# A change to a kernel

A Trainium2 kernel in raw Bass. Each change is traced through the code before it is run; then its result is given, and at the end why.

## The inputs

From the reference program:

~~~python
D_MODEL = 1024
BATCH = 1
SEQ = 256
DEPTH = 2
CHUNK = 64
N_META = 16
N_PAD = CHUNK - N_META
N_MIXERS = 2
RMS_EPS = 1e-6
L2_EPS = 1e-6
GDN_QK_HEADS = 8
GDN_V_HEADS = 16
GDN_HEAD_DIM = 128
GDN_CONV = 4
GDN_KEY_DIM = GDN_QK_HEADS * GDN_HEAD_DIM
GDN_VAL_DIM = GDN_V_HEADS * GDN_HEAD_DIM
GDN_QKV_DIM = 2 * GDN_KEY_DIM + GDN_VAL_DIM
GDN_IN = GDN_QKV_DIM + GDN_VAL_DIM + 2 * GDN_V_HEADS
ML_HEADS = 4
ML_QK_DIM = 128
ML_V_DIM = 256
ML_GATE_CAP = 15.0
ML_QK_TOT = ML_HEADS * ML_QK_DIM
ML_V_TOT = ML_HEADS * ML_V_DIM
ML_IN = 2 * ML_QK_TOT + 2 * ML_V_TOT + 2 * ML_HEADS
FFN_DIM = 2816
FFN_CONV = 3
N_GDN_LAYERS = (DEPTH + 1) // 2
N_ML_LAYERS = DEPTH // 2
CONV_WIDTH = 512
CONV_K = 3
SWA_HEADS = 8
SWA_KV_HEADS = 2
SWA_HEAD_DIM = 64
WINDOW = 128
SWA_BLOCK = 128
GLA_HEADS = 4
GLA_DK = 64
GLA_DV = 128
GLA_GATE_RANK = 16
GLA_GATE_TAU = 16.0
GLA_CHUNK = 64
MLA_HEADS = 4
MLA_Q_RANK = 256
MLA_KV_RANK = 128
MLA_NOPE = 64
MLA_ROPE = 32
MLA_V = 128
MLA_BLOCK = 128
def setup_inputs(seed=0):
    out = dict(first_inputs(seed))
    for name, value in second_inputs(seed + 1).items():
        if name != "x":
            out[name + "_2"] = value
    return out
def setup_inputs(seed=0):
    import zlib
    import numpy as np
    out = dict(_drawn_inputs(seed))
    spreads = {}
    factors = {'ev_sinks_2': 8.0,
     'od_gla_w_gate_2': 3.784,
     'od_gla_b_gate_2': 8.0,
     'od_gla_norm_g_2': 8.0,
     'od_mla_q_norm_g_2': 8.0,
     'od_mla_kv_norm_g_2': 8.0}
    for name, (base, spread) in spreads.items():
        noise = np.random.default_rng([zlib.crc32(name.encode()), seed]).standard_normal(out[name].shape)
        drawn = base * np.exp(spread * noise) if base else spread * noise
        out[name] = __import__('jax').numpy.asarray(drawn.astype(out[name].dtype))
    for name, factor in factors.items():
        out[name] = (out[name] * factor).astype(out[name].dtype)
    return out
~~~

## The kernel

This version passes the check below. Parts that the changes do not touch are left out, as marked.

~~~python
from contextlib import ExitStack
import numpy as np
import concourse.bass as bass
from concourse import mybir
from concourse.alu_op_type import AluOpType as ALU
F32 = mybir.dt.float32
F32R = mybir.dt.float32r
ACT = mybir.ActivationFunctionType
AX = mybir.AxisListType.X
P = 128
D = 1024
KC = D // P
N_META, SEQ = 16, 256
T1 = N_META + SEQ
# ... lines 15 to 18 left out
GK, GV, GD = 8, 16, 128
CHUNKS = ((0, T1 % P), (T1 % P, P), (T1 % P + P, P))
NCH, HEAD_T = len(CHUNKS), T1 % P
LEVELS = [1 << s for s in range(1, HEAD_T.bit_length() - 1)]
NF = NCH - 1
GROWS = 48
MH, MV = 4, 256
# ... lines 26 to 36 left out
WORK = 6720
# ... lines 38 to 46 left out
    def mark(self, name):
        self.seen += 1
        base, turns = self.loop or (0, 1)
        self.table[name] = (base, self.seen, turns)
        return self.sem, 1
    def repeat(self, turns):
        return _Repeat(self, turns)
    def at(self, name, i=None):
        if not self.counted and name not in self.table:
            return self.sem, 1
        base, seen, turns = self.table[name]
        per_turn = self.table.get(("per turn", base), 0)
        if i is None:
            return self.sem, base + (turns - 1) * per_turn + seen
        return self.sem, i * per_turn + (base + seen)
# ... lines 62 to 73 left out
PARAMS = [
# ... lines 75 to 78 left out
    ("gdn_gates", KC * GROWS), ("gla_w", 256),
# ... lines 80 to 85 left out
CONSTS = [
    ("ident", 128), ("ones", 128), ("upto", 128), ("neg_chunk", P), ("levels", len(LEVELS) * P), ("level0_t", P),
    ("later", P), ("until", P), ("spread", P), ("khead", GK), ("parity", 2), ("strip", 63), ("pick", 16), ("qsum", GROWS),
# ... lines 89 to 105 left out
def constants():
# ... lines 107 to 109 left out
    put("ident", np.eye(P, dtype=np.float32))
    put("ones", np.ones((P, P), np.float32))
    put("upto", (r <= q).astype(np.float32))
# ... lines 113 to 118 left out
    block = r // HEAD_T == q // HEAD_T
    put("later", (block & (r > q)).astype(np.float32))
    put("until", (block & (r <= q)).astype(np.float32))
    put("spread", (r[:HEAD_T] == q % HEAD_T).astype(np.float32))
    put("khead", (r // HEAD_T == np.arange(GK)[None]).astype(np.float32))
    put("parity", (r // HEAD_T % 2 == np.arange(2)[None]).astype(np.float32))
    put("strip", np.broadcast_to(np.isin(np.arange(63), (15, 47)), (P, 63)).astype(np.float32))
    put("pick", np.where(np.isin(r[:GROWS] - np.arange(16)[None], (0, 32)), 1.0, 0.0).astype(np.float32))
    cols = np.arange(GROWS)[None]
    put("qsum", np.where((cols % 32 < GV) & (cols % 32 // 2 == r[:GK]), GD * GD * RMS_EPS, 0.0).astype(np.float32))
# ... lines 129 to 132 left out
    cos, sin = np.ones((96, T2), np.float32), np.zeros((96, T2), np.float32)
# ... lines 134 to 144 left out
def lay_out(a):
# ... lines 146 to 203 left out
    zero = np.zeros(GV, np.float32)
# ... lines 205 to 210 left out
    put("gdn_gates", gates.reshape(KC, P, GROWS).transpose(1, 0, 2).reshape(P, -1))
# ... lines 212 to 223 left out
def build(nc, stream, params, consts, mla, hs_in, out, table):
    ctx = ExitStack()
    def sb(name, shape):
        return ctx.enter_context(nc.sbuf_tensor(name, shape, F32))
    def sem(name):
        return ctx.enter_context(nc.semaphore(name))
    def shared(name, shape, other, other_shape):
        with nc.sbuf_tensor(name, shape, F32) as first:
            pass
        return first, ctx.enter_context(nc.sbuf_tensor(other, other_shape, F32R))
# ... lines 234 to 242 left out
    rs, rsr = shared("rs", [P, 2, T1], "rsr", [P, 2, T1])
    egr = ctx.enter_context(nc.sbuf_tensor("egr", [P, T1], F32R))
    pickr = ctx.enter_context(nc.sbuf_tensor("pickr", [P, 16], F32R))
# ... lines 246 to 248 left out
    tabs = sb("tabs", [P, NCH * GROWS + 6 * NCH * GV])
# ... lines 250 to 252 left out
    work = sb("work", [P, WORK])
    bank = [ctx.enter_context(nc.psum_tensor(f"bank{i}", [P, 512], F32)) for i in range(8)]
    def pv(name, k=0, n=1, rows=P):
        lo = AT[name][0] + k
        return par[0:rows, lo:lo + n]
    def cn(name, rows=P, lo=0, cols=None):
        a, b = CAT[name]
        return con[0:rows, a + lo:a + lo + cols if cols else b]
    ones, ident = cn("ones"), cn("ident")
    PLAIN = range(FIRST_BLOCK["gdn_in"] + 2 * GK + GV + AHEAD, FIRST_BLOCK["gdn_out"])
# ... lines 263 to 276 left out
    def S(phase, engine):
        key = f"{phase}_{engine}"
        if key not in steps:
            steps[key] = Steps(sem(key), table, key)
        return steps[key]
# ... lines 282 to 321 left out
    def split_all(engine, split, phase, lo=0, count=None):
# ... lines 323 to 338 left out
        mm = nc.tensor.matmul
# ... lines 340 to 398 left out
        def rows(k, i=None, ms=range(8), done=True):
# ... lines 400 to 428 left out
    def pe_sum(pe, name, g, src, T):
        pe.wait_ge(bank_free, g + 1)
        for m in range(KC):
            pe.wait_ge(*S("norm", "act").at(f"{name}_{m}"))
            last = nc.tensor.matmul(bank[g % 8][:, 0:T], ones, src(m), start=(m == 0), stop=(m == KC - 1))
        last.then_inc(*S("norm", "pe").mark(name))
    def act_scale(act, name, g, dst, T, count, eps, lo=0, meanwhile=lambda: None):
# ... lines 436 to 440 left out
    def first_pe(pe, name, g):
        own = head_v[:, 0:P]
        pe.wait_ge(*S("init", "pool").at("ones"))
# ... lines 444 to 494 left out
    def keep_clock(pe, g, n, lo=0, t=0):
# ... lines 496 to 498 left out
    def sums_pe(pe, name, src, g, parts, T, lo=0):
        for m, first, last_one in parts:
# ... lines 501 to 504 left out
            last = nc.tensor.matmul(bank[g % 8][:, lo:T], ones, ap, start=first, stop=last_one)
# ... lines 506 to 508 left out
        lo = POST_FIRST[name]
# ... lines 510 to 516 left out
        lo = POST_FIRST[name]
# ... lines 518 to 526 left out
        v, lo = S("norm", "dve"), POST_FIRST[name]
# ... lines 528 to 553 left out
    def pair_sum(dve, name, m, T, lo=0):
# ... lines 555 to 557 left out
    def four_sum(dve, name, m, T, lo=0):
# ... lines 559 to 562 left out
    def fours_in_wave(pe, name, g, T, lo=0):
# ... lines 564 to 616 left out
    def conv_first(steps_, tag, tiles, taps, a, lo=0):
# ... lines 618 to 622 left out
    def conv_rest(dve, steps_, first, tag, tiles, i, taps, lo=0):
# ... lines 624 to 691 left out
        st, a_, b0 = S("ffn", "dve"), S("ffn", "act"), FIRST_BLOCK[f"up{f}"]
# ... lines 693 to 750 left out
    at = lambda ap, c: ap[:, CHUNKS[c][0]:CHUNKS[c][0] + CHUNKS[c][1]]
    wk = lambda lo, n: work[:, lo:lo + n]
    flat = lambda ap: ap.rearrange("p a b -> p (a b)")
    over = lambda ap, n: ap.unsqueeze(1).to_broadcast([ap.shape[0], n, ap.shape[1]])
    alone = lambda ap, n: ap.unsqueeze(2).to_broadcast([ap.shape[0], ap.shape[1], n])
    pairs_of = lambda ap, n: ap.rearrange("p (a t) -> p a t", t=n)
    FULL = slice(HEAD_T, T1)
    NB = GV * NF
    row_x, row_t = work[0:GROWS, 0:T1], work[0:GROWS, T1:2 * T1]
    eg_row, rk_row = work[0:GROWS, 4096:4096 + T1], work[0:GROWS, 4096 + T1:4096 + 2 * T1]
    ssq_row = work[0:GK, 6400:6400 + T1]
    o_row = work[0:GROWS, 6000:6000 + T1]
# ... lines 763 to 779 left out
    el0 = tabs[:, NCH * GROWS + 5 * NCH * GV:NCH * GROWS + 5 * NCH * GV + 2]
# ... lines 781 to 783 left out
    state = pairs_of(flat(xf[:, :, :])[:, 0:GV * P], P)
    qd_pair = lambda k: pairs_of(flat(xf[:, :, :])[:, 2048 + k % 4 * 512:2560 + k % 4 * 512], 256)
    d_buf, v_buf = ([flat(mix[:, :, :])[:, 768 * s + 256 * i:768 * s + 256 * i + 256] for i in range(3)] for s in range(2))
    vd_buf = [flat(mix[:, :, :])[:, 1536 + 256 * i:1792 + 256 * i] for i in range(2)]
    o_sq = [wk(4096 + T1 * i, T1) for i in range(7)]
    tok = tabs[:, 0:NCH * GROWS].rearrange("p (c r) -> p c r", r=GROWS)
    G_tok, bias, el, eG, gt = (tabs[:, NCH * GROWS + n * NCH * GV:NCH * GROWS + (n + 1) * NCH * GV] for n in range(5))
# ... lines 791 to 797 stand in the diff
    ORDER = [(k, c) for g in range(2) for c in (1, 2) for k in range(4 * g, 4 * g + 4)]
    NSTEP = len(ORDER)
    B_OUT = (2, 3, 4, 5, 6, 7, 0, 1)
    B_Y64 = ((2, 5), (7, 1))
    def gates_pe(pe, name, g, cols, base, width, T, rhs, ready):
        w = pv(base, 0, KC * width).rearrange("p (k n) -> p k n", k=KC)
        for n, (lo, m) in enumerate(cols):
# ... lines 805 to 810 left out
    def gdn_gates_act(act):
        g, a_ = G["gdn_g"], S("gdn", "act")
        A = nc.scalar.activation
        rows = lambda name: pv(name, rows=GROWS)
        act.wait_ge(*S("gates", "pe").at("gdn0"))
        A(row_x, bank[g % 8][0:GROWS, 0:T1], ACT.Identity, bias=rows("gdn_dt"), scale=rows("gdn_sign")).then_inc(bank_free, 1)
        act.wait_ge(bank_free, 8 + g + 1)
        A(row_t, row_x, ACT.Abs).then_inc(*a_.mark("abs"))
        A(rows("gdn_a_log"), rows("gdn_a_log"), ACT.Exp).then_inc(*a_.mark("ea"))
        act.wait_ge(*a_.at("abs"))
        A(row_t, row_t, ACT.Exp, scale=-1.0).then_inc(*a_.mark("e"))
        act.wait_ge(*a_.at("e"))
# ... lines 823 to 829 stand in the diff
        nc.vector.scalar_tensor_tensor(row_t, row_x, 0.0, row_t, ALU.max, ALU.add).then_inc(*v.mark("sp"))
        dve.wait_ge(*v.at("sp"))
        nc.vector.tensor_scalar(row_t, row_t, pv("gdn_a_log", rows=GROWS), -1.0, ALU.mult, ALU.mult).then_inc(*v.mark("rows"))
# ... lines 833 to 838 stand in the diff
            nc.gpsimd.tensor_tensor(dst, big[:, t, :], big[:, t, :], ALU.mult).then_inc(*pl.mark(f"sq{t}"))
    def gdn_in_tiles(j, i):
        lo = AT["gdn_conv"][0]
        W = par[:, lo:lo + 128].rearrange("p (t k) -> p t k", k=4)
# ... lines 843 to 864 left out
    Z0 = FIRST_BLOCK["gdn_in"] + 2 * GK + GV
    def z_pe(pe, j):
# ... lines 867 to 870 left out
        elif j == 1:
            pe.wait_ge(*S("gdn", "dve").at(f"kn{GK - 1}"))
        else:
            pe.wait_ge(*S("gdn", "act").at(f"z{j - 2}"))
# ... lines 875 to 884 left out
    def z_out_act(act, j):
        act.wait_ge(block_used, Z0 + j + 1)
        nc.scalar.activation(big[:, 32 + j, :], bank[3 + j % 2][:, 0:T1], ACT.Copy).then_inc(*S("gdn", "act").mark(f"z{j}"))
    def gdn_pe(pe):
        m, v, a_, pl = S("gdn", "pe"), S("gdn", "dve"), S("gdn", "act"), S("gdn", "pool")
        mm, tr = nc.tensor.matmul, nc.tensor.transpose
# ... lines 891 to 893 left out
        for c in range(NCH):
            last = tr(bank[6][:, c * GROWS:(c + 1) * GROWS], row_t[:, first(c)], ident[0:GROWS, 0:GROWS])
        last.then_inc(*m.mark("tok"))
        for k in range(GK):
            pe.wait_ge(*pl.at(f"sq{GK + k}"))
            last = mm(bank[7][0:GROWS, 0:T1], strip(k), sq[:, k, :], start=(k == 0), stop=(k == GK - 1))
        last.then_inc(*m.mark("ssk"))
# ... lines 901 to 912 stand in the diff
                last = mm(bank[0][0:GROWS, 0:T1], strip(k), mix[:, k, :], start=(k == 0), stop=(k == GK - 1))
            if k == GK - 1:
                last.then_inc(*m.mark("ssq"))
# ... lines 916 to 922 stand in the diff
            key_scale(k)
        query_squares(range(3, GK))
        for k in range(3, 6):
            key_scale(k)
        pe.wait_ge(*v.at("c_tmp"))
        pe.wait_ge(*a_.at("gt"))
        def transposed0(l):
            pe.wait_ge(*(v.at(f"U0_{l - 1}") if l else pl.at("cU")))
            for g in range(2):
                last = tr(bank[2][:, 256 + g * P:384 + g * P], U0[:, g * P:(g + 1) * P], ident)
# ... lines 933 to 943 left out
        def v_tokens(g):
            if g > 1:
                pe.wait_ge(*a_.at(f"vt{g - 2}"))
# ... lines 947 to 949 left out
            for a in range(2):
                for c in (1, 2):
                    last = tr(bank[KB[g % 2]][:, a * 256 + (c - 1) * P:a * 256 + c * P], at(big[:, 16 + 2 * g + a, :], c), ident)
            last.then_inc(*m.mark(f"vt{g}"))
        for k in range(GK):
# ... lines 955 to 965 left out
                pe.wait_ge(*a_.at(f"D{k - 2}"))
            if k == 0:
                pe.wait_ge(*a_.at("ssq"))
                pe.wait_ge(*v.at("g_row"))
# ... lines 970 to 976 stand in the diff
            for c in (1, 2):
                last = tr(bank[5][:, (c - 1) * P:c * P], at(kn, c), ident)
            last.then_inc(*m.mark(f"kt{k}"))
            if k == 0:
                key_scale(6)
                key_scale(7)
            if k == 1:
                pe.wait_ge(*pl.at("kn0"))
                mm(bank[2][:, 256:384], kn0, kn0, start=True, stop=True)
                mm(bank[2][:, 384:512], kn0, big[:, 0:8, 0:HEAD_T], start=True, stop=True).then_inc(*m.mark("ckk"))
            if k == 2:
                pe.wait_ge(*v.at("st"))
                pe.wait_ge(*a_.at("ckk"))
                mm(bank[2][:, 256:258], cn("later"), st[:, 0:2], start=True, stop=True).then_inc(*m.mark("cH"))
            if k == 3:
                pe.wait_ge(*pl.at("later1"))
                pe.wait_ge(*a_.at("el0"))
                for g in range(2):
                    last = mm(bank[2][:, 256 + g * P:384 + g * P], later_g[:, g * P:(g + 1) * P], cn("until"), start=True, stop=True)
                last.then_inc(*m.mark("cE"))
            if k == 4:
                z_pe(pe, 1)
                pe.wait_ge(*a_.at("cD"))
                tr(bank[2][:, 256:384], kn0, ident).then_inc(*m.mark("ckst"))
            if k == 5:
                pe.wait_ge(*a_.at("kst"))
                pe.wait_ge(*pl.at("v0"))
                for g in range(2):
                    last = tr(bank[2][:, 256 + g * P:384 + g * P], v0[:, g * P:(g + 1) * P], ident)
# ... lines 1006 to 1102 left out
        def prior(n):
# ... lines 1104 to 1111 left out
            mm(bank[n % 2][:, 0:256], at(big[:, 8 + k, :], c), flat(state[:, 2 * k:2 * k + 2, :]), start=True, stop=True).then_inc(*m.mark(f"P{n}"))
            if c == 1:
                if n:
                    pe.wait_ge(*v.at(f"qd{n - 1 if n != 8 else 3}"))
# ... lines 1116 to 1122 stand in the diff
            if n < 2:
                pe.wait_ge(*a_.at("u64_0"))
                pe.wait_ge(*v.at("u64_0"))
            if n == 1:
# ... lines 1127 to 1157 left out
        def squares(g, heads):
            for h in heads:
                pe.wait_ge(*a_.at(f"sq{h}"))
                last = mm(bank[7][0:GROWS, 0:T1], strip(h), o_sq[h % 7], start=False, stop=(h % 8 == 7))
                last.then_inc(*m.mark(f"ss{h}"))
        def first_square(g):
            if g:
# ... lines 1165 to 1171 stand in the diff
                prior(n)
            for h in ROWS_FIRST.get(n, ()):
                row(h)
            if 1 <= n <= NSTEP:
# ... lines 1176 to 1190 left out
    ROW_BANK = {5: 0, 6: 1, **{h: (7, 0, 1)[(h - 8) % 3] for h in range(8, 16)}}
    row_bank = lambda h: ROW_BANK.get(h, 6)
    def gdn_row_pe(pe, h):
        v, a_ = S("gdn", "dve"), S("gdn", "act")
        pe.wait_ge(*v.at(f"ro{h // 8}"))
# ... lines 1196 to 1202 stand in the diff
    def gdn_banks_read(pe, b):
        v, a_ = S("gdn", "dve"), S("gdn", "act")
        pe.wait_ge(*{2: a_.at("v14"), 3: a_.at("v15"), 4: v.at("o14"), 5: v.at("o15"), 6: v.at("f7"), 7: v.at("f14"),
                     0: v.at("f15"), 1: v.at("f13")}[b])
    def gdn_act(act):
# ... lines 1208 to 1214 stand in the diff
        A(rk_row, rk_row, ACT.Exp, scale=-0.5).then_inc(*a_.mark("rk"))
        act.wait_ge(*a_.at("rk"))
        A(rk_r, rk_row, ACT.Copy).then_inc(*a_.mark("rk_hi"))
        act.wait_ge(*m.at("sums"))
        A(g_row, bank[1][0:GROWS, 0:T1], ACT.Copy).then_inc(*a_.mark("g_hi"))
        A(eg_row, bank[1][0:GROWS, 0:T1], ACT.Exp).then_inc(*a_.mark("eg"))
# ... lines 1221 to 1224 left out
        A(ssq_row, bank[0][0:GK, 0:T1], ACT.Copy).then_inc(*a_.mark("ssq"))
        act.wait_ge(*a_.at("eg"))
        A(egr[0:GROWS, :], eg_row, ACT.Copy).then_inc(*a_.mark("eg_hi"))
# ... lines 1228 to 1232 left out
        def v_tokens(g):
            act.wait_ge(*m.at(f"vt{g}"))
            A(big[:, 16 + 2 * g:18 + 2 * g, FULL], pairs_of(bank[KB[g % 2]][:, :], 256), ACT.Copy).then_inc(*a_.mark(f"vt{g}"))
        for k in range(GK):
# ... lines 1237 to 1260 left out
            if k == 4:
                z_out_act(act, 1)
                act.wait_ge(*m.at("ckst"))
                for s in range(2):
                    A(kst[s], bank[2][:, 256:384], ACT.Copy, scale=cn("parity", P, s, 1)).then_inc(*a_.mark("kst" if s else "ksta"))
# ... lines 1266 to 1293 left out
        A(big[:, 16:32, 0:HEAD_T].rearrange("p (k g) i -> p g k i", g=2), bank[2][:, CB].rearrange("p (g k i) -> p g k i", g=2, k=GK),
# ... lines 1295 to 1327 left out
        def row_scale(g):
            ro = (g_row, rk_r)[g]
# ... lines 1330 to 1332 left out
            A(o_row, bank[7][0:GROWS, 0:T1], ACT.Ln, scale=1.0 / GD, bias=con_eps[0:GROWS, 1:2]).then_inc(*a_.mark(f"ln{g}"))
# ... lines 1334 to 1368 left out
    def gdn_hi(act, k):
        act.wait_ge(*S("gdn", "pe").at(f"P{NSTEP - 1}"))
        act.wait_ge(*S("gdn", "dve").at(f"f{k}"))
# ... lines 1372 to 1377 left out
    def gdn_dve(dve):
        m, v, a_, pl = S("gdn", "pe"), S("gdn", "dve"), S("gdn", "act"), S("gdn", "pool")
        tt, ts, stt = nc.vector.tensor_tensor, nc.vector.tensor_scalar, nc.vector.scalar_tensor_tensor
        dve.wait_ge(*a_.at("rk_hi"))
        tt(rk_r[32:48], rk_row[32:48], rk_r[32:48].bitcast(F32), ALU.subtract).then_inc(*v.mark("rk"))
        def key_scaled(k):
            dve.wait_ge(*m.at(f"rb{k}"))
            tt(big[:, 8 + k, :], big[:, 8 + k, :], bank[RB[k % len(RB)]][:, 0:T1], ALU.mult).then_inc(*v.mark(f"kn{k}"))
# ... lines 1386 to 1388 left out
        tt(g_row[32:48], bank[1][32:48, 0:T1], g_row[32:48].bitcast(F32), ALU.subtract).then_inc(*v.mark("g_row"))
# ... lines 1390 to 1392 left out
        by_c = lambda t: t.rearrange("p (c h) -> p c h", c=NCH)
        tt(by_c(bias), tok[:, :, GV:2 * GV], by_c(G_tok), ALU.subtract).then_inc(*v.mark("bias"))
        dve.wait_ge(*v.at("bias"))
        tt(el, bank[6][:, 192:240], bias, ALU.add).then_inc(*v.mark("ela"))
        tt(c_tmp.rearrange("p (t k g) -> p t k g", t=2, g=2), bank[6][:, 240:272].rearrange("p (t k g) -> p t k g", t=2, g=2),
           cn("khead").unsqueeze(1).unsqueeze(3).to_broadcast([P, 2, GK, 2]), ALU.mult).then_inc(*v.mark("c_tmp"))
        dve.wait_ge(*v.at("c_tmp"))
        nc.vector.reduce_sum(st.rearrange("p (t g) -> p t g", t=2), c_tmp.rearrange("p (t k g) -> p t g k", t=2, g=2), axis=AX).then_inc(*v.mark("st"))
        for k in range(3, GK):
            key_scaled(k)
        dve.wait_ge(*a_.at("eg_hi"))
        tt(egr[32:48, :], eg_row[32:48], egr[32:48, :].bitcast(F32), ALU.subtract).then_inc(*v.mark("eg"))
        dve.wait_ge(*a_.at("eG"))
        ts(eG, eG, -1.0, None, ALU.mult).then_inc(*v.mark("eG"))
        def below0(l):
            dve.wait_ge(*m.at(f"cX{l}"))
            tt(pairs_of(X0, P), pairs_of(bank[2][:, CB], P), over(cn("levels", P, l * P, P), 2), ALU.mult).then_inc(*v.mark(f"X0_{l}"))
# ... lines 1410 to 1412 left out
        for k in range(GK):
# ... lines 1414 to 1417 left out
        dve.wait_ge(*v.at(f"A{GK - 1}"))
# ... lines 1419 to 1473 left out
        for n in range(NSTEP + 3):
            if n < NSTEP:
# ... lines 1476 to 1483 left out
                if c == 1:
# ... lines 1485 to 1487 left out
                    tt(qd_pair(k), over(big[:, k, FULL], 2), pairs_of(bank[7][:, :], 256), ALU.mult).then_inc(*v.mark(f"qd{n}"))
            for h in ROWS_FIRST.get(n, ()):
                gdn_scaled(dve, h, row_bank(h))
            if 1 <= n <= NSTEP and ORDER[n - 1][1] == 1:
# ... lines 1492 to 1495 left out
                tt(pairs_of(vd_buf[(n - 1) % 2][:, :], P), pairs_of(v_buf[(n - 1) % 3][:, :], P),
                   alone(el[:, GV + 2 * k:GV + 2 * k + 2], P), ALU.mult).then_inc(*v.mark(f"vd{n - 1}"))
# ... lines 1498 to 1510 left out
            if n == 13:
                dve.wait_ge(*a_.at("ro0"))
                tt(g_row[32:48], o_row[32:48], g_row[32:48].bitcast(F32), ALU.subtract).then_inc(*v.mark("ro0"))
            for h in ROWS_LAST.get(n, ()):
                gdn_scaled(dve, h, row_bank(h))
# ... lines 1516 to 1518 left out
        tt(rk_r[32:48], o_row[32:48], rk_r[32:48].bitcast(F32), ALU.subtract).then_inc(*v.mark("ro1"))
        for h in range(8, 16):
            gdn_scaled(dve, h, row_bank(h))
    def gdn_scaled(dve, h, b):
        dve.wait_ge(*S("gdn", "pe").at(f"r{h}"))
        dve.wait_ge(*S("gdn", "pool").at(f"x{h}"))
        nc.vector.scalar_tensor_tensor(big[:, 32 + h, :], bank[b][:, 0:T1], pv("gdn_norm"), big[:, 32 + h, :], ALU.mult, ALU.mult
                                       ).then_inc(*S("gdn", "dve").mark(f"f{h}"))
# ... lines 1527 to 1534 left out
    def gdn_pool(pool):
        m, v, a_, pl = S("gdn", "pe"), S("gdn", "dve"), S("gdn", "act"), S("gdn", "pool")
        tt = nc.gpsimd.tensor_tensor
        pool.wait_ge(conv_taken, 8 + CONV0["gdn_in"] + 32)
        nc.gpsimd.memset(u_lane, 0.0).then_inc(*pl.mark("clear"))
        pool.wait_ge(*pl.at("clear"))
        nc.gpsimd.memset(wk(5120, 1024)[:, 0:1024:33], 1.0).then_inc(*pl.mark("eye"))
        nc.gpsimd.tensor_copy(v0.rearrange("p (g k i) -> p g k i", g=2, k=GK),
                              big[:, 16:32, 0:HEAD_T].rearrange("p (k g) i -> p g k i", g=2)).then_inc(*pl.mark("v0"))
        pool.wait_ge(*v.at(f"kn{GK - 1}"))
        nc.gpsimd.tensor_copy(kn0.rearrange("p (k i) -> p k i", k=GK), big[:, 8:16, 0:HEAD_T]).then_inc(*pl.mark("kn0"))
        pool.wait_ge(*v.at("st"))
        for g in range(2):
            tt(later_g[:, g * P:(g + 1) * P], cn("later"), st[:, g:g + 1].to_broadcast([P, P]), ALU.mult).then_inc(*pl.mark(f"later{g}"))
        for k in range(GK):
# ... lines 1550 to 1556 left out
            if k == 4:
                pool.wait_ge(*a_.at("cD"))
                pool.wait_ge(block_used, Z0 + 1)
                tt(pairs_of(D0, P), pairs_of(D0, P), over(cn("until"), 2), ALU.mult).then_inc(*pl.mark("cD"))
# ... lines 1561 to 1564 left out
                tt(pairs_of(U0, P), pairs_of(A0, P), over(cn("level0_t"), 2), ALU.mult).then_inc(*pl.mark("u0"))
                pool.wait_ge(*pl.at("u0"))
                tt(pairs_of(U0, P), over(ident, 2), pairs_of(U0, P), ALU.subtract).then_inc(*pl.mark("cU"))
        pool.wait_ge(*v.at(f"A{GK - 1}"))
        pool.wait_ge(*pl.at(f"att{GK - 1}"))
# ... lines 1570 to 1579 left out
    OFF = (0, T1, T1 + 144)
    r4 = lambda n: work[0:MH, n * T1:(n + 1) * T1]
    f_row, i_row, s_row, t4_row, bsum_row, cmax_row, m_row, c_row = (r4(n) for n in range(8))
    c_tok = work[:, 2180:2192]
    zbuf, pbuf = work[:, 2200:2632], [work[:, 2640:3072], work[:, 5992:6424]]
    em = [work[:, 3080:3352], work[:, 5720:5992]]
    rden = work[:, 3360:3632]
    vt = work[:, 3640:4408].rearrange("p (b d) -> p b d", b=3)
    n_sq = [work[:, 5176 + s * T1:5176 + (s + 1) * T1] for s in range(2)]
    d_sq = work[:, 6424:6424 + T1]
    ML_FIRST = 13
    _b = lambda n: bank[(G["ml_in"] + n) % 8]
    ML_A, ML_B, ML_C, ML_D, ML_E, ML_F = (_b(n) for n in (5, 6, 7, 10, 11, 12))
    ml_bank = lambda t: _b(t) if t < ML_FIRST else _b(8 + (t - ML_FIRST) % 2)
    VB = [(ML_D, ML_E)] + [(ML_A, ML_B)] * (MH - 1)
    def ml_gates_act(act, split):
        g, s, v = G["ml_in"], S("ml", "act"), S("ml", "dve")
        A = nc.scalar.activation
# ... lines 1598 to 1600 left out
        A(i_row, bank[g % 8][0:MH, 0:T1], ACT.Copy).then_inc(*s.mark("row_i"))
        A(f_row, bank[g % 8][32:32 + MH, 0:T1], ACT.Copy).then_inc(bank_free, 1)
        split(2)
        act.wait_ge(*v.at("row_f"))
        A(f_row, f_row, ACT.Identity, bias=pv("ml_fb", rows=MH)).then_inc(*s.mark("fb"))
        A(i_row, i_row, ACT.Identity, bias=pv("ml_ib", rows=MH)).then_inc(*s.mark("ib"))
        act.wait_ge(*s.at("fb"))
        A(f_row, f_row, ACT.Tanh, scale=1.0 / GATE_CAP).then_inc(*s.mark("tf"))
        act.wait_ge(*s.at("ib"))
        A(i_row, i_row, ACT.Tanh, scale=1.0 / GATE_CAP).then_inc(*s.mark("i"))
# ... lines 1611 to 1614 left out
        A(s_row, s_row, ACT.Exp, scale=-GATE_CAP).then_inc(*s.mark("ef"))
        act.wait_ge(*s.at("ef"))
        A(s_row, s_row, ACT.Ln, bias=1.0).then_inc(*s.mark("lf"))
# ... lines 1618 to 1629 left out
    def ml_product(dve, t):
        s = S("ml", "dve")
# ... lines 1632 to 1634 left out
    def ml_tile_dve(dve, t):
        ml_product(dve, t)
        split_lo(dve, FIRST_BLOCK["ml_in"] + t + TAIL)
    def ml_gates_dve(dve):
# ... lines 1639 to 1644 stand in the diff
        tt(f_row, f_row, rs[0:MH, 0, :], ALU.mult).then_inc(*s.mark("row_f"))
        ml_product(dve, 1)
        ml_tile_dve(dve, 2)
        dve.wait_ge(*a_.at("lf"))
# ... lines 1649 to 1663 left out
        nc.vector.tensor_copy(cmax_row, mx).then_inc(*s.mark("cmax"))
        tt(m_row, mx, bsum_row, ALU.add).then_inc(*s.mark("m"))
        for t in range(9, 12):
            ml_tile_dve(dve, t)
    def ml_sigmoid(act, t):
        a_ = S("ml", "act")
        act.wait_ge(*((bank_free, 8 + G["ml_in"] + t + 1) if t < ML_FIRST else S("ml", "dve").at(f"tile{t}")))
# ... lines 1671 to 1683 left out
    def ml_tile_pe(pe, t):
# ... lines 1685 to 1688 left out
        else:
            pe.wait_ge(*S("ml", "dve").at(f"tile{t - 2}"))
# ... lines 1691 to 1693 left out
    def ml_tokens_pe(pe):
        m, v = S("ml", "pe"), S("ml", "dve")
        pe.wait_ge(*v.at("m"))
        pe.wait_ge(bank_free, 8 + G["ml_in"] + 8)
        for b, (lo, n) in enumerate(JB):
            last = nc.tensor.transpose(ML_C[0:n, 4 * b:4 * b + 4], c_row[:, lo:lo + n], ident[0:MH, 0:MH])
        last.then_inc(*m.mark("ctok"))
    def ml_weights_pe(pe, h):
# ... lines 1702 to 1710 stand in the diff
        last.then_inc(*m.mark(f"S{h}"))
    def ml_values_pe(pe, h):
        m, v, a_ = S("ml", "pe"), S("ml", "dve"), S("ml", "act")
        if h:
# ... lines 1715 to 1721 left out
        for d in range(2):
            for b, (lo, n) in enumerate(JB):
                last = nc.tensor.transpose(VB[h][d][0:n, b * P:(b + 1) * P], big[:, 8 + 2 * h + d, lo:lo + n], ident)
            last.then_inc(*m.mark(f"vt{h}{d}"))
    def ml_outputs_pe(pe, h):
        m, v, a_, pl = S("ml", "pe"), S("ml", "dve"), S("ml", "act"), S("ml", "pool")
        if h == 0:
            pe.wait_ge(bank_free, 8 + G["ml_in"] + 13)
        pe.wait_ge(*a_.at(f"vt{h}1"))
        if h:
            pe.wait_ge(*v.at(f"w{h - 1}1"))
# ... lines 1733 to 1740 stand in the diff
        pe.wait_ge(*a_.at(f"ds{h}"))
        for d in range(2):
            last = nc.tensor.matmul(ML_F[:, 0:T1], ones, n_sq[d], start=(d == 0), stop=(d == 1))
        last.then_inc(*m.mark(f"ss{h}"))
    def ml_pe(pe):
# ... lines 1746 to 1750 left out
        for h in range(MH):
            ml_outputs_pe(pe, h)
            if h + 1 < MH:
                ml_values_pe(pe, h + 1)
            ml_tile_pe(pe, 15 + 3 * h)
            if h + 1 < MH:
                ml_weights_pe(pe, h + 1)
            ml_norm_pe(pe, h)
            if h + 1 < MH:
                ml_tile_pe(pe, 16 + 3 * h)
                ml_tile_pe(pe, 17 + 3 * h)
    def ml_banks_read(pe, b):
        v = S("ml", "dve")
# ... lines 1764 to 1770 left out
    def ml_act(act):
        m, v, a_ = S("ml", "pe"), S("ml", "dve"), S("ml", "act")
        A = nc.scalar.activation
        step = lambda t: split_hi(act, FIRST_BLOCK["ml_in"] + t + TAIL)
        def weights(h):
# ... lines 1776 to 1778 left out
            A(em[h % 2], ML_B[:, 0:T1], ACT.Exp, scale=-2.0).then_inc(*a_.mark(f"em{h}"))
# ... lines 1780 to 1782 left out
        def values(h):
            for d in range(2):
                act.wait_ge(*m.at(f"vt{h}{d}"))
                bk = VB[h][d]
                A(vt[:, 0:2, d * P:(d + 1) * P], bk[:, 0:256].rearrange("p (b d) -> p b d", b=2), ACT.Copy).then_inc(*a_.mark(f"vta{h}{d}"))
                A(vt[0:16, 2, d * P:(d + 1) * P], bk[0:16, 256:384], ACT.Copy).then_inc(*a_.mark(f"vt{h}{d}"))
        def squares(h):
            for d in range(2):
# ... lines 1791 to 1793 left out
                A(n_sq[d], (ML_D, ML_E)[d][:, 0:T1], ACT.Square).then_inc(*a_.mark(f"sq{h}{d}"))
# ... lines 1795 to 1797 left out
            A(d_sq, ML_F[:, 0:T1], ACT.Square).then_inc(*a_.mark(f"ds{h}"))
# ... lines 1799 to 1811 left out
        for h in range(MH):
            squares(h)
            if h + 1 < MH:
# ... lines 1815 to 1817 left out
            if h + 1 < MH:
                weights(h + 1)
            scale(h)
            if h + 1 < MH:
# ... lines 1822 to 1830 left out
    def ml_dve(dve):
        m, v, a_ = S("ml", "pe"), S("ml", "dve"), S("ml", "act")
        ts, stt, tt = nc.vector.tensor_scalar, nc.vector.scalar_tensor_tensor, nc.vector.tensor_tensor
        def weights(h):
# ... lines 1835 to 1837 left out
            for b, (lo, n) in enumerate(JB):
                ts(zbuf[0:n, OFF[b]:OFF[b] + T1 - lo], ML_A[0:n, lo:T1], work[0:n, 2180 + 4 * b + h:2181 + 4 * b + h], 0.0,
                   ALU.subtract, ALU.max).then_inc(*v.mark(f"Z{h}" if b == 2 else f"Z{h}{b}"))
        def masked(h):
# ... lines 1842 to 1845 left out
            tt(pbuf[h % 2][:, 0:416], zbuf[:, 0:416], ML_C[:, 0:416], ALU.mult).then_inc(*v.mark(f"Pa{h}"))
            tt(pbuf[h % 2][0:16, 416:432], zbuf[0:16, 416:432], ML_C[0:16, 416:432], ALU.mult).then_inc(*v.mark(f"P{h}"))
# ... lines 1848 to 1851 left out
        def total(h):
# ... lines 1853 to 1856 left out
            stt(rden, d_sq, RMS_EPS * MV, ML_F[:, 0:T1], ALU.mult, ALU.add).then_inc(*v.mark(f"t{h}"))
        def scaled(h):
            dve.wait_ge(*a_.at(f"rs{h}"))
            for d in range(2):
                stt(mix[:, 2 * h + d, :], (ML_D, ML_E)[d][:, 0:T1], pv("ml_norm", 2 * h + d), rden, ALU.mult, ALU.mult).then_inc(*v.mark(f"w{h}{d}"))
# ... lines 1862 to 1882 left out
        for h in range(MH):
            larger(h)
            ml_tile_dve(dve, 15 + 3 * h)
            if h + 1 < MH:
                weights(h + 1)
            total(h)
            if h + 1 < MH:
                masked(h + 1)
            scaled(h)
            if h + 1 < MH:
# ... lines 1893 to 1898 left out
                    low(0)
                ml_tile_dve(dve, 17 + 3 * h)
        for h in (2, 3):
            gated(h)
# ... lines 1903 to 1908 stand in the diff
                o = pbuf[h % 2][0:n, OFF[b]:OFF[b] + n]
                nc.gpsimd.tensor_tensor(o, o, cn("upto")[0:n, 0:n], ALU.mult).then_inc(*pl.mark(f"P{h}" if b == 2 else f"P{h}{b}"))
    X = lambda k: hs[:, k, N_META:T1]
    yt, sqt = (lambda m: y[:, m, 0:T2]), (lambda m: sq[:, m, 0:T2])
# ... lines 1913 to 1923 left out
        name, g, a_ = f"ln{n}", G[f"lm{n}"], S("norm", "act")
# ... lines 1925 to 1939 left out
        st, a_ = S("norm", "dve"), S("norm", "act")
# ... lines 1941 to 2018 left out
        bk, wb, a_ = od_bank(t), w_bias[:, t % 8:t % 8 + 1], S("od", "act")
# ... lines 2020 to 2040 left out
    qrot = [work[0:96, 4160 + h * T2:4160 + (h + 1) * T2] for h in range(4)]
    krot = [work[0:96, 5184 + h * T2:5184 + (h + 1) * T2] for h in range(4)]
# ... lines 2043 to 2045 left out
    krr, tmp96 = work[0:96, 6208:6464], work[0:96, 6464:6720]
# ... lines 2047 to 2065 left out
    def swa_transposes(pe, j):
# ... lines 2067 to 2069 left out
        for t in range(8):
            kb, i = divmod(t, U)
            last = nc.tensor.transpose(bank[SCORE_BANKS[j][t // 4]][:, t % 4 * 128:t % 4 * 128 + 128],
                                       swa_p[j][:, i * W + kb * 128:i * W + kb * 128 + 128], ident)
# ... lines 2074 to 2100 left out
    def even_pe(pe):
        ev_tile_pe(pe, 6)
        pe.wait_ge(bank_free, 8 + G["ev_out"])
        for b in range(2):
            last = nc.tensor.transpose(bank[6][:, b * 128:(b + 1) * 128], big[:, 17, b * 128:(b + 1) * 128], ident)
        last.then_inc(*S("swa", "pe").mark("vt"))
# ... lines 2107 to 2124 left out
    def even_act(act):
        v, m, a_ = S("swa", "dve"), S("swa", "pe"), S("swa", "act")
        A = nc.scalar.activation
# ... lines 2128 to 2152 left out
        act.wait_ge(*m.at("vt"))
        A(vswa, bank[6][:, 0:256].rearrange("p (b d) -> p b d", b=2), ACT.Copy).then_inc(*a_.mark("vt"))
# ... lines 2155 to 2178 left out
    def even_dve(dve):
        v, m, a_, e = S("swa", "dve"), S("swa", "pe"), S("swa", "act"), S("ev", "dve")
        ts, stt, tt = nc.vector.tensor_scalar, nc.vector.scalar_tensor_tensor, nc.vector.tensor_tensor
        b0 = FIRST_BLOCK["ev_in"]
        mask, sinks = cn("swa_mask"), pv("sinks", 0, 8)
# ... lines 2184 to 2204 left out
        def masked(j):
# ... lines 2206 to 2209 left out
            mk = (mask if n else mask[:, 128:256]).unsqueeze(1).to_broadcast([P, per, W])
# ... lines 2211 to 2267 left out
    diag = [work[:, 128 * t:128 * t + 128] for t in range(2)]
    LA, LB = (work[:, 256 + 512 * s:768 + 512 * s].rearrange("p (b c) -> p b c", b=2) for s in range(2))
# ... lines 2270 to 2284 left out
        mm = nc.tensor.matmul
# ... lines 2286 to 2308 left out
        A, v, a_ = nc.scalar.activation, S("gla", "dve"), S("gla", "act")
# ... lines 2310 to 2319 left out
    def gla_keys_dve(dve, parts):
        v, tt = S("gla", "dve"), nc.vector.tensor_tensor
        b = decay_sum
        for part in parts:
            if part < PH:
                K4 = KG[part].rearrange("p t (n k) -> p t n k", k=64)
                r = RR[:, :, 0:NG].rearrange("p t (n g) -> p t n g", g=PH)[:, :, :, part]
                tt(K4, b.rearrange("p t (n k) -> p t n k", k=64), r.unsqueeze(3).to_broadcast([P, 2, NG // PH, 64]), ALU.subtract
# ... lines 2328 to 2330 left out
            else:
                n = part - PH
                size = 64 << n
                for t in range(2):
                    halves = b[:, t, :].rearrange("p (n two k) -> p n two k", two=2, k=size)
                    r = halves[:, :, 0, size - 1].unsqueeze(2).to_broadcast([P, T2 // (2 * size), size])
# ... lines 2337 to 2339 left out
    def gla_gate_pe(pe):
        mm = nc.tensor.matmul
# ... lines 2342 to 2344 left out
        for j in range(2):
            mm(OD_C[0][:, j * 256:(j + 1) * 256], glow[:, j * 128:(j + 1) * 128], pv("gla_w", 0, 256, 16), start=True, stop=False)
            for t in range(2):
                last = mm(OD_C[0][:, j * 256 + t * 128:j * 256 + t * 128 + 128], ones, diag[t], start=False, stop=(t == 1))
        last.then_inc(*S("gla", "pe").mark("gate"))
    def gla_cumulate_pe(pe):
        mm, upto = nc.tensor.matmul, cn("upto")
        pe.wait_ge(*S("gla", "dve").at("la"))
        for t in range(2):
            o, w = OD_C[0][:, t * 256:(t + 1) * 256], slice(t * 128, (t + 1) * 128)
            mm(o[:, 0:128], LA[:, 0, w], upto, start=True, stop=True)
            mm(o[:, 128:256], LA[:, 0, w], ones, start=True, stop=False)
            last = mm(o[:, 128:256], LA[:, 1, w], upto, start=False, stop=True)
        last.then_inc(*S("gla", "pe").mark("b"))
    def gla_values_pe(pe):
# ... lines 2360 to 2362 left out
        for h in range(4):
            for j in range(2):
                last = nc.tensor.transpose(OD_C[2 + j][:, h * 128:(h + 1) * 128], big[:, 4 + h, j * 128:(j + 1) * 128], ident)
        last.then_inc(*m.mark("vt"))
    def gla_outputs_pe(pe):
        mm, m, v, a_ = nc.tensor.matmul, S("gla", "pe"), S("gla", "dve"), S("gla", "act")
# ... lines 2369 to 2374 left out
        for h in range(4):
            pe.wait_ge(*a_.at(f"sq{h}"))
            mm(GB[h][:, 0:T2], ones, gs[h], start=True, stop=True).then_inc(*m.mark(f"ss{h}"))
# ... lines 2378 to 2406 left out
        if bank[b] in OD_X:
            pe.wait_ge(*S("od", "act").at(f"tile{15 + OD_X.index(bank[b])}"))
        elif bank[b] in OD_C[0:2]:
# ... lines 2410 to 2412 left out
    def odd_act(act):
        m, a_, d, dp = S("gla", "pe"), S("gla", "act"), S("mla", "act"), S("mla", "pe")
        A = nc.scalar.activation
# ... lines 2416 to 2435 left out
        for t in range(2):
            last = A(diag[t], ident, ACT.Copy, scale=pv("gla_b", t))
# ... lines 2438 to 2451 left out
        A(LB, LB, ACT.Exp, scale=-1.0).then_inc(*a_.mark("e"))
        act.wait_ge(*a_.at("e"))
        A(LB, LB, ACT.Ln, bias=1.0).then_inc(*a_.mark("ln"))
# ... lines 2455 to 2481 left out
        act.wait_ge(*m.at("vt"))
        for j in range(2):
            A(vg[:, j, :], OD_C[2 + j][:, :], ACT.Copy).then_inc(*a_.mark(f"vt{j}"))
# ... lines 2485 to 2510 left out
    def odd_dve(dve):
        m, v, a_, pl = S("gla", "pe"), S("gla", "dve"), S("gla", "act"), S("gla", "pool")
# ... lines 2513 to 2515 left out
        def masks():
            dve.wait_ge(*m.at(f"s{PARTS[-1]}"))
            dve.wait_ge(*pl.at("gp"))
            for h in range(4):
                for lo in (0, 64):
                    both = lambda ap: ap[lo:lo + 64].rearrange("p (b q) -> p b q", q=256)[:, :, lo:128]
                    mask = cn("upto")[lo:lo + 64, lo:128].unsqueeze(1).to_broadcast([64, 2, 128 - lo])
# ... lines 2523 to 2547 left out
        tt(groups(QG), groups(decay_sum), RR.unsqueeze(3).to_broadcast([P, 2, NG, GR]), ALU.subtract).then_inc(*v.mark("dq"))
# ... lines 2549 to 2584 left out
        a_, pl = S("gla", "act"), S("gla", "pool")
# ... lines 2586 to 2611 left out
    mla_p = [work[:, 0:512], work[:, 512:1536]]
    mla_t = [work[:, 2048:2560], work[:, 2560:3584]]
    mla_s = lambda n, k: work[:, 4096 + 8 * k + 4 * n:4100 + 8 * k + 4 * n]
    MK = [OD_C[1 - h // 2][0:64, (h % 2) * T2:(h % 2 + 1) * T2] for h in range(4)]
    def mla_norm_pe(pe):
        mm, a_ = nc.tensor.matmul, S("mla", "act")
        pe.wait_ge(*a_.at("sq2"))
        for t in range(2):
            mm(OD_C[1][:, 0:T2], ones, csq[t], start=(t == 0), stop=(t == 1))
        mm(OD_C[1][:, T2:2 * T2], ones, csq[2], start=True, stop=True).then_inc(*S("mla", "pe").mark("ss"))
    def mla_heads_pe(pe):
        m, v, a_, mm = S("mla", "pe"), S("mla", "dve"), S("mla", "act"), nc.tensor.matmul
# ... lines 2624 to 2638 left out
        m, v, mm = S("mla", "pe"), S("mla", "dve"), nc.tensor.matmul
# ... lines 2640 to 2653 left out
    def mla_transposes_pe(pe, n):
        W = 128 * (n + 1)
        pe.wait_ge(*S("mla", "dve").at(f"p{n}"))
        for j in range(n + 1):
            for u in range(4):
                last = nc.tensor.transpose(MS[n][j][:, u * 128:(u + 1) * 128], mla_p[n][:, u * W + j * 128:u * W + (j + 1) * 128], ident)
# ... lines 2660 to 2669 left out
        m, a_ = S("mla", "pe"), S("mla", "act")
        A = nc.scalar.activation
# ... lines 2672 to 2678 left out
        v, a_ = S("mla", "dve"), S("mla", "act")
# ... lines 2680 to 2684 left out
    def mla_rope_key(dve):
        v, tt = S("mla", "dve"), nc.vector.tensor_tensor
        cos, sin = cn("cos", 96), cn("sin", 96)
# ... lines 2688 to 2694 left out
    def mla_rope_queries(dve):
        m, v = S("mla", "pe"), S("mla", "dve")
        tt = nc.vector.tensor_tensor
        cos, sin = cn("cos", 96), cn("sin", 96)
# ... lines 2699 to 2705 left out
    def mla_masked(dve, n):
# ... lines 2707 to 2709 left out
        mask = cn("mla_mask")
        mk = (mask if n else mask[:, 128:256]).unsqueeze(1).to_broadcast([P, per, W])
# ... lines 2712 to 2751 left out
    def _(pool):
        nc.gpsimd.memset(head_v[:, :], 1.0).then_inc(*S("init", "pool").mark("ones"))
# ... lines 2754 to 2867 left out
    def _(pe):
        first_pe(pe, "pre0", G["pre0"])
        pe.wait_ge(loaded, 16)
        gates_pe(pe, "gdn", G["gdn_g"], ((0, GROWS),), "gdn_gates", GROWS, T1, xk, lambda k: S("norm", "dve").at(f"pre0_x{k}"))
# ... lines 2872 to 2875 left out
        pe_wide(pe, "gdn_out", G["gdn_out"], mix_ready("gdn"), gdn_banks_read, gdn_rows_between)
# ... lines 2877 to 2882 left out
        pe_wide(pe, "ml_out", G["ml_out"], mix_ready("ml"), ml_banks_read)
# ... lines 2884 to 2918 left out
~~~

## The check

Each version is built for the chip and then run in the instruction-level simulator with its race detector on. The run must end, and the outputs must be finite and agree with the reference within bounds. A version can fail by a data race, a semaphore race, a deadlock, NaN or inf, wrong values, a read of memory that it has not written, or a refusal by the build. The simulator fills memory that was never written with NaN and refuses most reads of bytes that still belong to an earlier tile.

## Change 1, to the kernel above

~~~diff
--- before.py
+++ after.py
@@ -791,7 +791,9 @@
     col = lambda t, c, h: t[:, c * GV + h:c * GV + h + 1]
     g_row, rk_r = rsr[0:GROWS, 0, :], rsr[0:GROWS, 1, :]
     strip = lambda t: cn("strip", P, 15 - t, GROWS)
-    pick = lambda t: pickr[0:GROWS, t:t + 1].to_broadcast([GROWS, P])
+    pick = lambda t: pickr[:, t:t + 1].to_broadcast([P, P])
+    g_all, rk_all = rsr[:, 0, :], rsr[:, 1, :]
+    ssq_all = work[:, 6400:6400 + T1]
     RB = (7, 4, 2)
     KB, EB = (6, 7), (0, 1)
     CB = slice(256, 512)
@@ -823,7 +825,7 @@
         A(row_t, row_t, ACT.Ln, bias=1.0).then_inc(*a_.mark("softplus"))
         A(identr[:, :], ident, ACT.Copy).then_inc(*a_.mark("identr"))
         A(negr[:, :], cn("neg_chunk"), ACT.Copy).then_inc(*a_.mark("negr"))
-        A(pickr[0:GROWS, :], cn("pick", GROWS), ACT.Copy).then_inc(*a_.mark("pickr"))
+        A(pickr[:, :], cn("pick"), ACT.Copy).then_inc(*a_.mark("pickr"))
     def gdn_gates_dve(dve):
         v, a_ = S("gdn", "dve"), S("gdn", "act")
         dve.wait_ge(*a_.at("softplus"))
@@ -833,6 +835,10 @@
     def gdn_squares_pool(pool):
         pl, c0 = S("gdn", "pool"), CONV0["gdn_in"]
         pool.wait_ge(*S("gates", "pe").at("gdn0"))
+        nc.gpsimd.memset(rsr[:, :, :].bitcast(F32), 0.0).then_inc(*pl.mark("clear_rows"))
+        nc.gpsimd.memset(egr[:, :].bitcast(F32), 0.0).then_inc(*pl.mark("clear_eg"))
+        nc.gpsimd.memset(tabs[:, 0:GROWS], 0.0).then_inc(*pl.mark("clear_tok"))
+        nc.gpsimd.memset(ssq_all, 0.0).then_inc(*pl.mark("clear_ssq"))
         for t in range(2 * GK):
             pool.wait_ge(conv_taken, 8 + c0 + t + 1)
             dst = (mix, sq)[t // GK][:, t % GK, :]
@@ -901,12 +907,12 @@
         z_pe(pe, 0)
         pe.wait_ge(bank_free, 8 + G["gdn_out"])
         pe.wait_ge(*a_.at("tok"))
-        mm(bank[6][:, 240:272], cn("spread", HEAD_T), tok[0:HEAD_T, 0, 0:32], start=True, stop=True)
+        mm(bank[6][:, 240:272], cn("spread"), tok[:, 0, 0:32], start=True, stop=True)
         upto = cn("upto")
         for c, (lo, n) in enumerate(CHUNKS):
-            mm(bank[1][0:GROWS, lo:lo + n], tok[0:n, c, :], upto[0:n, 0:n], start=True, stop=True)
-            mm(bank[6][:, 144 + c * GV:160 + c * GV], upto[0:n, :], tok[0:n, c, 0:GV], start=True, stop=True)
-            last = mm(bank[6][:, 192 + c * GV:208 + c * GV], ones[0:n, :], tok[0:n, c, 0:GV], start=True, stop=True)
+            mm(bank[1][0:GROWS, lo:lo + n], tok[:, c, :], upto[:, 0:n], start=True, stop=True)
+            mm(bank[6][:, 144 + c * GV:160 + c * GV], upto, tok[:, c, 0:GV], start=True, stop=True)
+            last = mm(bank[6][:, 192 + c * GV:208 + c * GV], ones, tok[:, c, 0:GV], start=True, stop=True)
         last.then_inc(*m.mark("sums"))
         def query_squares(ks):
             for k in ks:
@@ -916,7 +922,7 @@
         def key_scale(k):
             if k >= len(RB):
                 pe.wait_ge(*v.at(f"kn{k - len(RB)}"))
-            mm(bank[RB[k % len(RB)]][:, 0:T1], pick(k), rk_r, start=True, stop=True).then_inc(*m.mark(f"rb{k}"))
+            mm(bank[RB[k % len(RB)]][:, 0:T1], pick(k), rk_all, start=True, stop=True).then_inc(*m.mark(f"rb{k}"))
         query_squares(range(3))
         pe.wait_ge(*v.at("rk"))
         for k in range(3):
@@ -970,7 +976,7 @@
             e = bank[EB[k % 2]]
             mm(pairs_of(e[:, :], P), identr[:, :], over(negr[:, :], 4), start=True, stop=False)
             for a in range(2):
-                last = mm(e[:, 256 * a:256 * a + 256], pick(2 * k + a), g_row[:, FULL], start=False, stop=(a == 1))
+                last = mm(e[:, 256 * a:256 * a + 256], pick(2 * k + a), g_all[:, FULL], start=False, stop=(a == 1))
             last.then_inc(*m.mark(f"E{k}"))
             if k:
                 pe.wait_ge(*a_.at(f"kt{k - 1}"))
@@ -1116,7 +1122,7 @@
                 else:
                     pe.wait_ge(*a_.at("u64_1"))
                 for a in range(2):
-                    last = mm(bank[7][:, 256 * a:256 * a + 256], pick(2 * k + a), egr[0:GROWS, FULL], start=True, stop=True)
+                    last = mm(bank[7][:, 256 * a:256 * a + 256], pick(2 * k + a), egr[:, FULL], start=True, stop=True)
                 last.then_inc(*m.mark(f"eg{n}"))
         def values(n):
             k, c = ORDER[n]
@@ -1165,7 +1171,7 @@
                 pe.wait_ge(*a_.at("ln0"))
             else:
                 pe.wait_ge(*v.at("qd11"))
-            mm(bank[7][0:GROWS, 0:T1], cn("qsum", GK), ssq_row, start=True, stop=False)
+            mm(bank[7][0:GROWS, 0:T1], cn("qsum"), ssq_all, start=True, stop=False)
         row = lambda h: gdn_row_pe(pe, h)
         for n in range(NSTEP + 2):
             if n < NSTEP:
@@ -1196,7 +1202,7 @@
         read = {0: v.at("S11"), 5: v.at("d14"), 6: v.at("d15"), 8: a_.at("ln1")}
         same = [g for g in range(h) if row_bank(g) == row_bank(h)]
         pe.wait_ge(*(read[h] if h in read else v.at(f"f{same[-1]}")))
-        nc.tensor.matmul(bank[row_bank(h)][:, 0:T1], pick(h), (g_row, rk_r)[h // 8], start=True, stop=True).then_inc(*S("gdn", "pe").mark(f"r{h}"))
+        nc.tensor.matmul(bank[row_bank(h)][:, 0:T1], pick(h), (g_all, rk_all)[h // 8], start=True, stop=True).then_inc(*S("gdn", "pe").mark(f"r{h}"))
     def gdn_rows_between(pe, k):
         for h in ((8, 9, 10), (11, 12, 13), (14, 15))[k]:
             gdn_row_pe(pe, h)
@@ -1208,7 +1214,8 @@
         m, v, a_, pl = S("gdn", "pe"), S("gdn", "dve"), S("gdn", "act"), S("gdn", "pool")
         A = nc.scalar.activation
         act.wait_ge(*m.at("tok"))
-        A(tabs[:, 0:NCH * GROWS], bank[6][:, 0:NCH * GROWS], ACT.Copy).then_inc(*a_.mark("tok"))
+        A(tabs[0:HEAD_T, 0:GROWS], bank[6][0:HEAD_T, 0:GROWS], ACT.Copy).then_inc(*a_.mark("tok0"))
+        A(tabs[:, GROWS:NCH * GROWS], bank[6][:, GROWS:NCH * GROWS], ACT.Copy).then_inc(*a_.mark("tok"))
         act.wait_ge(*m.at("ssk"))
         A(rk_row, bank[7][0:GROWS, 0:T1], ACT.Ln, bias=con_eps[0:GROWS, 0:1]).then_inc(*a_.mark("rk_ln"))
         act.wait_ge(*a_.at("rk_ln"))
@@ -1639,6 +1646,7 @@
         s, a_ = S("ml", "dve"), S("ml", "act")
         ts, stt, tt = nc.vector.tensor_scalar, nc.vector.scalar_tensor_tensor, nc.vector.tensor_tensor
         dve.wait_ge(*S("norm", "act").at("pre2_scale"))
+        dve.wait_ge(*S("ml", "pool").at("clear"))
         split_lo(dve, FIRST_BLOCK["ml_in"] + 1 + TAIL)
         dve.wait_ge(bank_free, 8 + G["ml_in"] + 1)
         tt(i_row, i_row, rs[0:MH, 0, :], ALU.mult).then_inc(*s.mark("row_i"))
@@ -1702,9 +1710,9 @@
         m, v, a_ = S("ml", "pe"), S("ml", "dve"), S("ml", "act")
         if h:
             pe.wait_ge(*a_.at(f"vt{h}1"))
-        sel = ident[0:MH, h:h + 1].to_broadcast([MH, P])
-        nc.tensor.matmul(ML_A[:, 0:T1], sel, cmax_row, start=True, stop=True)
-        nc.tensor.matmul(ML_B[:, 0:T1], sel, m_row, start=True, stop=True).then_inc(*m.mark(f"rows{h}"))
+        sel = ident[:, h:h + 1].to_broadcast([P, P])
+        nc.tensor.matmul(ML_A[:, 0:T1], sel, work[:, 5 * T1:6 * T1], start=True, stop=True)
+        nc.tensor.matmul(ML_B[:, 0:T1], sel, work[:, 6 * T1:7 * T1], start=True, stop=True).then_inc(*m.mark(f"rows{h}"))
         pe.wait_ge(*v.at(f"P{h - 1}" if h else "ctok"))
         for b, (lo, n) in enumerate(JB):
             last = nc.tensor.matmul(ML_C[0:n, OFF[b]:OFF[b] + T1 - lo], big[:, 4 + h, lo:lo + n], big[:, h, lo:T1], start=True, stop=True)
@@ -1733,8 +1741,8 @@
         pe.wait_ge(*pl.at(f"P{h}"))
         for d in range(3):
             for b, (lo, n) in enumerate(JB):
-                w = ones[0:n, :] if d == 2 else work[0:n, 3640 + b * 256 + d * P:3640 + b * 256 + (d + 1) * P]
-                last = nc.tensor.matmul((ML_D, ML_E, ML_F)[d][:, lo:T1], w, pbuf[h % 2][0:n, OFF[b]:OFF[b] + T1 - lo], start=(b == 0), stop=(b == 2))
+                w = ones if d == 2 else vt[:, b, d * P:(d + 1) * P]
+                last = nc.tensor.matmul((ML_D, ML_E, ML_F)[d][:, lo:T1], w, pbuf[h % 2][:, OFF[b]:OFF[b] + T1 - lo], start=(b == 0), stop=(b == 2))
             last.then_inc(*m.mark(f"n{h}{d}"))
     def ml_norm_pe(pe, h):
         m, a_ = S("ml", "pe"), S("ml", "act")
@@ -1903,6 +1911,10 @@
             low(h)
     def ml_pool(pool):
         v, pl = S("ml", "dve"), S("ml", "pool")
+        nc.gpsimd.memset(work[:, 5 * T1:7 * T1], 0.0).then_inc(*pl.mark("clear_rows"))
+        nc.gpsimd.memset(vt[:, 2, :], 0.0).then_inc(*pl.mark("clear_vt"))
+        for q in pbuf:
+            nc.gpsimd.memset(q[:, 416:432], 0.0).then_inc(*pl.mark("clear"))
         for h in range(MH):
             pool.wait_ge(*v.at(f"P{h}"))
             for b, (lo, n) in enumerate(JB):
~~~

### Trace

1. The hunks, in order.
 - `pick` becomes 128 rows of `pickr`; `g_all`, `rk_all` (`rsr`) and `ssq_all` (`work` 6400:6672) are new names.
 - `pickr` is filled on all 128 rows.
 - `gdn_squares_pool` gains four GpSimd memsets: `rsr`, `egr`, `tabs[:, 0:48]`, `ssq_all`.
 - The `spread` and `sums` matmuls read all rows of `tok`, `upto`, `ones`.
 - `key_scale`, `E{k}`, `eg{n}`, `qsum` and `r{h}` contract over 128 rows.
 - The copy of `tok` is split into `tok0` (rows 0:16) and `tok`.
 - DVE waits on the ML pool's `clear`.
 - ML row, value and sum matmuls widen over `work`, `vt`, `pbuf`.
 - `ml_pool` begins with memsets of `work` 1360:1904, `vt[:, 2, :]` and two `pbuf` tails.

2. Shapes. T1 = 272, HEAD_T = 272 % 128 = 16, and the chunks are (0,16), (16,128), (144,128). The head matmul was `tok[0:16, 0, :]` with `upto[0:16, 0:16]`. It is now `tok[:, 0, :]` with `upto[:, 0:16]`. For rows r >= 16 and columns q < 16, `r <= q` is false, so those weights are 0. The two bank[6] sums for c = 0 use full `upto` and full `ones`, whose rows 16:127 are not all zero. Their result depends on `tok` rows 16:127 of chunk 0 being zero, which is what `clear_tok` and the narrow `tok0` copy provide. For c = 1 and 2, n = 128 and nothing changes.

3. Do the padded constant rows exist? `pick` is built from `r[:GROWS]`, `spread` from 16 rows and `qsum` from 8. The body of `put` and the allocation of its array are left out, so the fill cannot be confirmed. Zero in both operands gives the old sums; finite padding opposite a zeroed operand also does.

4. `rsr` aliases `rs`. Can `clear_rows` destroy a scale still in use? The memset follows `pool.wait_ge(*S("gates", "pe").at("gdn0"))`. The gates call on PE is handed a ready function for every `pre0_x{k}` on DVE. Those products are the consumers of the pre0 scale, and they complete before the gates matmuls that read them. That use is ordered before the clear.

5. Clear before the new values. `rk_row` is produced only after `m.at("ssk")`, and PE waits `sq{GK + k}` up to `sq15` on the pool's semaphore before that mark. The count for `sq15` includes the four clears issued earlier, so `rk_hi`, `g_hi`, `eg_hi` and `ssq` all follow completed clears. `g_all`, `rk_all` and `egr` have rows 48:127 zero, and rows 0:47 are written by the same lines as before. `first_square` reads `ssq_all`, whose rows 0:7 are the ACT copy; `qsum` is meant to be zero below row 7.

6. `clear_tok` against `tok0`. The pool writes `tabs[:, 0:48]` on all partitions, rows 0:15 included. ACT writes rows 0:15 after `act.wait_ge(*m.at("tok"))`. Is the pool ordered before that? The printed PE code marks `tok` before the loop that waits `sq8` to `sq15`, and ACT waits `ssk` only after the copy. Both chains start at `gdn0`: the pool goes straight to the clears, while ACT and DVE compute `abs`, `softplus`, `rows`, then the PE transposes. No printed wait joins the pool's clear to ACT's write. PE lines 891 to 893, before the transposes, and the conv code are left out and could contain the join. The PE reader is covered by `sq15`; the write after write on rows 0:15 is not covered by a printed line. It stays open.

7. Is f32r legal with the memset? `rsr[:, :, :].bitcast(F32)` is an SBUF target, legal for GpSimd, and zero is exact in either format. Whether the build insists that each producer of an f32r operand writes it as f32r is something the Trainium skill does not say. It remains a small risk.

8. ML arithmetic. `cmax_row` is r4(5) = 1360:1632 and `m_row` is r4(6) = 1632:1904, so the slices `5 * T1:6 * T1` and `6 * T1:7 * T1` match. `sel = ident[:, h:h + 1]` with h < 4 is zero on rows 4:127, so those rows must only be finite. For the last block, n = 16, OFF = 416 and the width is 16. `pbuf[:, 416:432]` rows 16:127 come from the memset, and `Pa` fills 0:416 on all rows. `vt[:, 2, :]` is 4152:4408, zero below row 16 because the ACT copy writes `vt[0:16, 2, ...]`. For blocks 0 and 1 n is already 128. Values are right if the clears land in time and nothing follows them.

9. Name `clear` in `ml_pool`. Two iterations mark it; `mark` overwrites the table entry, so `at("clear")` is the second count, 4 marks into `ml_pool`. DVE waits for all four. `cmax`, `m` and `P{h}` on DVE are later, and `vt` on ACT reaches them through PE and DVE. The downstream side closes.

10. The upstream side: what orders the ML memsets after earlier users of `work`? Previously the first pool instruction here followed `pool.wait_ge(*v.at(f"P{h}"))`. Now four memsets stand before any wait, and the added wait holds DVE, not the pool. DVE's own `pre2_scale` wait does not hold the pool either. GpSimd can thus reach them as soon as its earlier program ends.

11. Who owns those bytes earlier? `o_sq[0]` is 4096:4368 and `o_sq[1]` is 4368:4640. Heads 14 and 15 use slots 0 and 1 (h % 7). ACT writes them and PE reads them in `squares` after `sq{h}`. `vt[:, 2, :]` = 4152:4408 overlaps both. `pbuf[1]`'s tail, 6408:6424, lies inside `ssq_row` 6400:6672, which PE reads in `first_square(1)`. `gdn_pool` supplies `x{h}` to `gdn_scaled`; no printed line makes the pool wait for `ss14` or `ss15`, and a PE read of `o_sq[1]` is not implied by DVE work that `x15` needs. The FFN between the two layers may also use `work`.

12. Could another pool phase separate them? The pool program after its first memset (lines 2754 to 2867) and the `gdn_pool` tail are left out. The printed FFN line names `S("ffn", "dve")` and `S("ffn", "act")`, and no pool steps for it are printed. An unseen wait would close this; the printed lines do not.

13. Correction to step 8: a clear that runs early does not by itself give wrong ML values. `sel` zeroes stray `work` rows, but stray finite data in rows 16:127 of `vt` opposite zero `pbuf` tails also vanishes only if the tails stay zero. The first fault would be the unordered access itself, found by the detector.

14. Weighing. The new contractions are algebraically sound, and the `sq15` count covers the GDN row clears. Two orderings have no printed closing line: `clear_tok` against `tok0`, and the unguarded memsets at the head of `ml_pool` over `work` bytes that GDN PE and ACT use. Either one is two engines touching the same SBUF with nothing between them. The tabs pair would be met first, while the `ml_pool` pair has the weaker protection. Both could be closed by unseen waits, and the f32r memset is a lesser build risk. The forecast is a data race, held with moderate confidence.

Verdict before the run: it fails with a data race (chance of passing: 42 in 100).

### Result

The version failed with a data race.

~~~text
RaceCondition: Single-core race (core 0)
WRITE(tabs) without proper synchronization with prior op WRITE(tabs) which is Pool instruction #11, but this WRITE is only synchronized with Pool instructions through #8.
Prior Instruction I-217 :  PL Memset out=[dt.float32@tabs_set:[[432, 128], [1, 48]]] mode=Const constant=0  update:S[gdn_pool]++1
Current Instruction I-1187 : ACT Activation wait:S[gdn_pe]>=1 out=[dt.float32@tabs_set:[[432, 16], [1, 48]]] in=[dt.float32@bank6_set:[[512, 16], [1, 48]], 0, 1, 0] func=ActivationFunctionType.Copy  update:S[gdn_act]++1
~~~

## Trying a fix

Step 6 found this fault: I-217, Pool #11, is `clear_tok` on `tabs[:, 0:48]`, and I-1187 is ACT's `tok0` on rows 0:16. ACT waits only `gdn_pe` >= 1 and knows Pool through #8. It needs a wait on `clear_tok`; the open order of step 10 gets one on `pre2_scale`.

~~~diff
--- before.py
+++ after.py
@@ -1215,4 +1215,5 @@
         A = nc.scalar.activation
         act.wait_ge(*m.at("tok"))
+        act.wait_ge(*pl.at("clear_tok"))
         A(tabs[0:HEAD_T, 0:GROWS], bank[6][0:HEAD_T, 0:GROWS], ACT.Copy).then_inc(*a_.mark("tok0"))
         A(tabs[:, GROWS:NCH * GROWS], bank[6][:, GROWS:NCH * GROWS], ACT.Copy).then_inc(*a_.mark("tok"))
@@ -1912,4 +1913,5 @@
     def ml_pool(pool):
         v, pl = S("ml", "dve"), S("ml", "pool")
+        pool.wait_ge(*S("norm", "act").at("pre2_scale"))
         nc.gpsimd.memset(work[:, 5 * T1:7 * T1], 0.0).then_inc(*pl.mark("clear_rows"))
         nc.gpsimd.memset(vt[:, 2, :], 0.0).then_inc(*pl.mark("clear_vt"))
~~~

The first wait orders `tok0` after `clear_tok`, which itself needs only `gdn0`, so no cycle forms. The second holds the ML clears until the pre2 norm, which likely follows every GDN and FFN use of `work`; DVE already waits for the same mark before `clear`. The main risk is a hidden user of `work` 6400:6672 between `clear_ssq` and the `qsum` matmul, or a constant column without finite padding. Passing is somewhat more likely than not. Chance of passing: 62 in 100.

The patched version passed the check.

The run confirms that the `clear_tok` wait cures the reported race; the patched version was not run on a chip. The ML clears' wait on `pre2_scale` was not tested alone and may be more order than needed: its choice rests on left-out lines about users of `work`. It gives up any overlap of those clears with work before `pre2_scale`. The widened contractions all stay.

## Why change 1 failed

The deciding rule comes from the Trainium skill's architecture overview: the engines run in parallel and are ordered only by semaphores. Before the change the printed lines held no Pool write to these columns, so nothing needed protecting. A chip could be harmed: a clear that landed after the copy would leave the head chunk's gate values zero. How often that would happen is not run.

The trace in hindsight. The forecast was right, and step 6 decided it: it named the exact pair and found no printed wait joining them. Step 14 put this pair first.

The second suspect, the memsets at the head of `ml_pool`, is not settled by the runs. The first run stopped at the `tabs` pair, and the patched version put a wait in front of them. Left-out lines may already have ordered them, as step 12 allowed, so step 14's "with nothing between them" is shown for the `tabs` pair only.

Steps 3 and 7 are settled for the check: the padding and the f32r memset were accepted.

To carry over. When a clear is added on one engine so that a later partial write by another engine leaves the padding zero, check that the partial writer itself is ordered after the clear, by its own wait or through a chain of waits as in step 5; a wait held by the eventual reader does not order the two writes unless the writer then waits for a later signal of that reader.
